# A change to a kernel

A Trainium2 kernel in raw Bass. Each change is traced through the code before it is run; then its result is given, and at the end why.

## The inputs

From the reference program:

~~~python
D_MODEL = 2048
BATCH = 1
SEQ = 256
DEPTH = 2
GRID_W = 64
CTX_LEN = 256
D_MIX = D_MODEL
D_CONV = D_MIX // 4
D_LRU = D_MIX // 4
HEAD_DIM = 128
N_Q_HEADS = (D_MIX // 2) // HEAD_DIM
N_KV_HEADS = 2
GQA_GROUP = N_Q_HEADS // N_KV_HEADS
D_ATTN = N_Q_HEADS * HEAD_DIM
D_KV = N_KV_HEADS * HEAD_DIM
CONV_WIDTH = 31
LRU_CONV_WIDTH = 4
LRU_BLOCKS = 8
LRU_BLOCK = D_LRU // LRU_BLOCKS
LRU_C = 8.0
WINDOW = 128
Q_BLOCK = 128
ROPE_BASE = 10000.0
EPS = 1e-6
OFF_LRU_X = 0
OFF_K = OFF_LRU_X + D_LRU
OFF_V = OFF_K + D_KV
OFF_MEM_END = OFF_V + D_KV
OFF_CONV_GLU = OFF_MEM_END
OFF_CONV_GATE = OFF_CONV_GLU + 2 * D_CONV
OFF_LRU_GATE = OFF_CONV_GATE + D_CONV
OFF_Q = OFF_LRU_GATE + D_LRU
OFF_ATTN_GATE = OFF_Q + D_ATTN
D_IN = OFF_ATTN_GATE + D_ATTN
kernel_name = "hybrid_conv_rglru_swa_prefix_dit"
_drawn_inputs = setup_inputs
def setup_inputs(seed: int = 0) -> dict:
    key = jax.random.key(seed)
    ks = jax.random.split(key, 24)
    f32 = jnp.float32
    def nrm(k, shape, s):
        return jax.random.normal(k, shape, f32) * s
    a0 = jax.random.uniform(ks[20], (DEPTH, 2, D_LRU), f32, 0.9, 0.999)
    return {
        "x": nrm(ks[0], (BATCH, SEQ, D_MODEL), 1.0),
        "c": nrm(ks[1], (BATCH, D_MODEL), 1.0),
        "ctx": nrm(ks[2], (BATCH, CTX_LEN, D_MODEL), 1.0),
        "c_ctx": nrm(ks[3], (D_MODEL,), 1.0),
        "norm_g": 1.0 + nrm(ks[4], (DEPTH, D_MODEL), 0.02),
        "w_ada": nrm(ks[5], (DEPTH, D_MODEL, 3 * D_MODEL), 0.5 * D_MODEL ** -0.5),
        "b_ada": nrm(ks[6], (DEPTH, 3 * D_MODEL), 0.02),
        "w_in": nrm(ks[7], (DEPTH, D_MODEL, D_IN), D_MODEL ** -0.5),
        "dw_w": nrm(ks[8], (DEPTH, CONV_WIDTH, D_CONV), CONV_WIDTH ** -0.5),
        "dw_b": nrm(ks[9], (DEPTH, D_CONV), 0.02),
        "ln_g": 1.0 + nrm(ks[10], (DEPTH, D_CONV), 0.02),
        "ln_b": nrm(ks[11], (DEPTH, D_CONV), 0.02),
        "pw_w": nrm(ks[12], (DEPTH, D_CONV, D_CONV), D_CONV ** -0.5),
        "pw_b": nrm(ks[13], (DEPTH, D_CONV), 0.02),
        "lru_conv_w": nrm(ks[14], (DEPTH, 2, LRU_CONV_WIDTH, D_LRU), LRU_CONV_WIDTH ** -0.5),
        "lru_conv_b": nrm(ks[15], (DEPTH, 2, D_LRU), 0.02),
        "lru_w_r": nrm(ks[16], (DEPTH, 2, LRU_BLOCKS, LRU_BLOCK, LRU_BLOCK), LRU_BLOCK ** -0.5),
        "lru_b_r": nrm(ks[17], (DEPTH, 2, D_LRU), 0.02),
        "lru_w_i": nrm(ks[18], (DEPTH, 2, LRU_BLOCKS, LRU_BLOCK, LRU_BLOCK), LRU_BLOCK ** -0.5),
        "lru_b_i": nrm(ks[19], (DEPTH, 2, D_LRU), 0.02),
        "lru_lam": jnp.log(a0) - jnp.log1p(-a0),
        "attn_sink": nrm(ks[21], (DEPTH, N_Q_HEADS), 1.0),
        "w_out": nrm(ks[22], (DEPTH, D_MIX, D_MODEL), D_MIX ** -0.5),
        "final_g": 1.0 + nrm(ks[23], (D_MODEL,), 0.02),
    }
def setup_inputs(seed=0):
    import zlib
    import numpy as np
    out = dict(_drawn_inputs(seed))
    spreads = {}
    factors = {'ctx': 2.679,
     'norm_g': 8.0,
     'b_ada': 3.052,
     'dw_b': 8.0,
     'ln_g': 8.0,
     'ln_b': 8.0,
     'pw_b': 8.0,
     'lru_conv_b': 5.924,
     'lru_b_r': 8.0,
     'lru_b_i': 8.0,
     'attn_sink': 8.0,
     'final_g': 2.881}
    for name, (base, spread) in spreads.items():
        noise = np.random.default_rng([zlib.crc32(name.encode()), seed]).standard_normal(out[name].shape)
        drawn = base * np.exp(spread * noise) if base else spread * noise
        out[name] = __import__('jax').numpy.asarray(drawn.astype(out[name].dtype))
    for name, factor in factors.items():
        out[name] = (out[name] * factor).astype(out[name].dtype)
    return out
~~~

## The kernel

This version passes the check below. Parts that the changes do not touch are left out, as marked.

~~~python
from contextlib import ExitStack
import numpy as np
import concourse.bass as bass
from concourse import mybir
F32 = mybir.dt.float32
F32R = mybir.dt.float32r
ACT = mybir.ActivationFunctionType
ALU = mybir.AluOpType
AX = mybir.AxisListType
P = 128
D = 2048
DT = D // P
LAT, CTX = 256, 256
TOK = LAT + CTX
LAYERS = 2
HD = 128
HEADS, KV_HEADS, GROUP = 8, 2, 4
SCALE = HD ** -0.5
QB = 128
# ... lines 20 to 24 left out
ADA_KINDS = 3
SHIFT, SCL, GATE = range(3)
# ... lines 27 to 33 left out
BLOCKS = [[("x", t) for t in range(CT)] + first + REST for first in (KV + GLU, GLU + KV)]
NB = len(BLOCKS[0])
B_OUT = NB - DT
B_Q = BLOCKS[0].index(("q", 0))
COLUMN = {"x": 0, "k": 512, "v": 768, "a": 1024, "b": 1536, "cg": 2048, "lg": 2560, "q": 3072, "ag": 4096}
BOTH = "xkv"
OPEN = [7, 4]
SIDE = 4
QT = DT // 4
CK = 2
CHUNKS = DT // CK
FRONT = 4
# ... lines 46 to 52 stand in the diff
LRU_TAPS = [[7, 8, 10, 12], [4, 6, 9, 11]]
LRU_MM = [[8, 10, 12, 14], [6, 9, 11, 13]]
LRU_ROOT = [[9, 11, 13, 15], [7, 10, 12, 14]]
LRU_SCAN = [[10, 12, 14, 16], [8, 11, 13, 15]]
CONV_AT = [12, 8]
CONV_TAPS = [[4, 3, 2, 3, 3, 4, 3, 3, 3, 3, 4, 3, 3, 3, 3, 3, 3, 3, 3, 3],
             [1, 1, 2, 0, 6, 7, 6, 5, 1, 2, 3, 2, 1, 3, 2, 4, 4, 1, 2, 3, 3, 3]]
LN_SUM, LN_VAR, LN_ACT = [32, 31], [33, 33], [34, 34]
# ... lines 61 to 68 stand in the diff
KV_SPLIT = 18
SPLIT = (0,)
ROW_GATES = (0,)
ROPE_AT = [{9: 4, 10: 5, 17: 16, 18: 17, 19: 18, 20: 19, 25: 24, 26: 25, 27: 26, 28: 27},
           {13: 12, 14: 13, 17: 16, 18: 17, 19: 18, 20: 19, 25: 24, 26: 25, 27: 26, 28: 27}]
def groups(l):
    if l == 0:
        out, s = {}, 22
        for kv in range(KV_HEADS):
            for ctx in (False, True):
                for qb in range(2):
                    out[s] = (kv, qb, ctx)
                    s += 2
        return out
    return {s: (kv, qb, False) for s, (kv, qb) in zip(LAST_GROUPS, ((0, 0), (0, 1), (1, 0), (1, 1)))}
FIRST = [("c", DT * 2), ("ones", P),
         ("norm_g", LAYERS * DT), ("final_g", DT), ("b_ada", LAYERS * ADA_KINDS * DT),
         ("dw_b", LAYERS * CT), ("ln_g", LAYERS * CT), ("ln_b", LAYERS * CT), ("pw_b", LAYERS * CT),
         ("lcw", LAYERS * 2 * CT * LTAPS), ("lcb", LAYERS * 2 * CT), ("b_r", LAYERS * 2 * CT),
         ("b_i", LAYERS * 2 * CT), ("lam", LAYERS * 2 * CT), ("sink", LAYERS * HEADS)]
# ... lines 89 to 128 left out
def stream():
    plan, gates = ada_plan(), gate1_plan()
    s = []
    for g in range(GROUPS):
        first, chunks = ada0(g), [("chunk", c) for c in group_chunks(g)]
# ... lines 134 to 153 left out
class Counts:
# ... lines 155 to 162 left out
    def up(self, name, *key, by=1):
        s = self.sem(name)
        self.n[name] += by
        self.marks[(name, *key)] = self.n[name]
        return s, by
    def at(self, name, *key):
        return self.sem(name), self.known[(name, *key)] if self.known else 1
    def ago(self, name, n=0):
        return self.sem(name), self.n[name] - n
def program(nc, io, known):
    ctx = ExitStack()
    with ctx:
        def sb(name, shape, dt=F32):
            return ctx.enter_context(nc.sbuf_tensor(name, shape, dt))
        def both(name, shape):
            base = nc.sbuf_base
            return sb(name, shape), nc.alloc_sbuf_tensor_at(name + "_r", shape, F32R, offset=base)
        def pb(name, shape):
            return ctx.enter_context(nc.psum_tensor(name, shape, F32))
# ... lines 182 to 189 stand in the diff
        wl = sb("w_lo", [P, 4, DT // 2 * P], F32R)
        T, TR = both("T", [P, 8, TOK])
        glu = sb("glu", [P, CT, 2, PAD + LAT + PAD])
        qreg = sb("qreg", [P, HEADS * TOK])
        kv, kv_lo = both("kv", [P, KV_HEADS * TOK + 4 * KV_HEADS * HD])
        bd, bd_r = both("bd", [P, 2, 2 * CT, P])
        kv_hi = bd_r[:, :, :, :].rearrange("p g n c -> p (g n c)")
        tbuf = sb("tbuf", [P, TOK])
        lnr = sb("lnr", [P, TOK])
        cstat = sb("cstat", [P, c_at(DT - 1) + 32])
        adasb = lnr
        small = sb("small", [P, N_SMALL])
        der = sb("der", [P, LAYERS * (2 * 2 * CT + 2 * CT + HEADS)])
        ada = sb("ada", [P, LAYERS, 2, ADA_KINDS * DT])
        A = sb("A", [P, LAYERS, 2, DT])
        st = sb("stats", [P, 6, 4])
        eps = sb("eps", [P, 1])
        rounded = sb("rounded", [P, 3, P], F32R)
        tiny = sb("tiny", [P, 3, 32])
        pick = sb("pick", [P, 64])
# ... lines 210 to 212 left out
        psS = pb("psum_scores", [P, 4, TOK])
# ... lines 214 to 220 left out
        at = {}
# ... lines 222 to 228 left out
        norm_g = at["norm_g"].rearrange("p (l k) -> p l k", l=LAYERS)
        b_ada = at["b_ada"].rearrange("p (l k) -> p l k", l=LAYERS)
# ... lines 231 to 238 left out
        s4n, s4 = cut(LAYERS * 2 * CT), cut(LAYERS * 2 * CT)
        lnhg, lnhb = cut(LAYERS * CT), cut(LAYERS * CT)
        nsink = cut(LAYERS * HEADS)
        C = Counts(nc, ctx, known)
        STREAM = stream()
        where = {s: i for i, s in enumerate(STREAM)}
        PLAN, GATES = ada_plan(), gate1_plan()
        GLOB = LAYERS * NB
        opened = where["w", OPEN[0]]
        beside_ring = [k for b, tiles in SCALE_ON_DVE.items() if b > SCALE_RING for k in tiles]
# ... lines 249 to 255 stand in the diff
            elif item[0] == "chunk":
                SLOT.append(CHUNK_SLOTS[item[1] % 2])
            else:
                SLOT.append(ADA0_SLOTS[n % len(ADA0_SLOTS)])
                n += 1
        def arrived(item):
            i = where[item]
            return C.sem(f"raw{SLOT[i]}"), 16 * SLOT[:i + 1].count(SLOT[i])
        def slot(i):
            if SLOT[i] < NRAW:
                return raw[:, SLOT[i], :]
            if SLOT[i] == GLU_SLOT:
                return glu[:, :, :, :].rearrange("p t s w -> p (t s w)")[:, 0:DT * P]
            if SLOT[i] == KV_SLOT:
                return kv[:, :]
            if SLOT[i] == BD_SLOT:
                return bd[:, :, :, :].rearrange("p g n c -> p (g n c)")
            return qreg[:, (SLOT[i] - Q_SLOTS[0]) * DT * P:(SLOT[i] - Q_SLOTS[0] + 1) * DT * P]
        def last_of(n):
            return max(i for i in range(opened) if SLOT[i] == n)
# ... lines 276 to 306 left out
        def bank(gb):
            l, b = divmod(gb, NB)
            if 6 <= b < OPEN[l]:
                return psM[:, :]
            return psS[:, b - 2, :] if 2 <= b < OPEN[l] else pB[gb % 2][:, :]
        def k_tile(b, i):
            return (i + CT) % DT if b >= B_OUT else i
        def y_parts(l):
            return slice(0, TOK) if l == 0 else slice(LAT, TOK)
        def y_at(l, b):
            if l == 0:
                return [CT - 1] if b == B_OUT else []
            if b == B_OUT:
                return list(range(CT))
            if l and b in (B_OUT - 3, B_OUT - 2):
                half = (DT - CT) // 2
                return list(range(CT + (b - B_OUT + 3) * half, CT + (b - B_OUT + 4) * half))
            return []
# ... lines 325 to 332 stand in the diff
            return qreg[:, i * DT * P:(i + 1) * DT * P]
        def Yv(l, m):
            return Y[:, m, :] if l == 0 else Y[:, m, LAT:TOK]
        def segs(ap):
            return ap.rearrange("p (s t) -> p s t", t=LAT)
# ... lines 338 to 341 left out
        def final_parts():
            return [(sum(FINAL[:i]), n) for i, n in enumerate(FINAL)]
        def squares(l):
            return (2, 3) if l else (0, 1, 2, 3)
        def lru_x(t, d):
            m = 8 + 4 * (t % 2) + 2 * d
            return Y[:, m:m + 2, LAT:TOK]
# ... lines 349 to 355 left out
        def conv_taps(l, b):
# ... lines 357 to 360 left out
            first = sum(plan[:b - CONV_AT[l]])
# ... lines 362 to 374 left out
        def _(sp):
            sp.dma_start(small[:, 0:N_FIRST], io["small"][:, 0:N_FIRST]).then_inc(*C.up("small_in", by=16))
# ... lines 377 to 379 left out
            sp.dma_start(T[:, 5, 0:3 * P], io["exact"]).then_inc(*C.up("exact_in", by=16))
            def gate_weights(l):
                sp.wait_ge(*(C.at("bd_zero", l) if l not in ROW_GATES else used(last_of(BD_SLOT))))
                for g in range(2):
                    for j in range(2):
                        side, part = (64 * (g ^ j), 0) if l in ROW_GATES else (64 * j, g)
                        sp.dma_start(bd[64 * j:64 * j + 64, part, :, side:side + 64],
                                     io["lru_w"][l, g, j]).then_inc(*C.up("bd_in", l, g, j, by=16))
            def residual(m):
                if m < 2:
                    sp.wait_ge(*C.at("att_out", 0, max(groups(0))))
                else:
                    sp.wait_ge(*C.at("evac_dve", B_OUT + m - 2))
                sp.dma_start(T[:, m % 2, :], io["xT"][:, m, :]).then_inc(*C.up(f"xs{m % 2}", m, by=16))
            def turn(l, s):
# ... lines 395 to 398 left out
                sp.wait_ge(*C.at("evac_act", l * NB + b))
                if n >= 2:
                    sp.wait_ge(*C.at("rope", l, *BLOCKS[l][order[n - 2]]))
                elif l:
                    sp.wait_ge(*C.at("ln_n", 0, CT - 1))
                    sp.wait_ge(*C.at("ada_tp", 1, GATE))
                if l == 0:
                    for step, items in PLAN.items():
                        for rows in items:
                            if step < s and rows[2] == DT - 1:
                                sp.wait_ge(*C.at("ada_tp", *rows[:2]))
# ... lines 410 to 415 left out
            for i, item in enumerate(STREAM):
                freed = None
                if SLOT[i] in SLOT[:i]:
                    freed = i - 1 - SLOT[:i][::-1].index(SLOT[i])
                    sp.wait_ge(*used(freed))
# ... lines 421 to 426 left out
                elif item[0] == "chunk":
                    src = io["w_blocks"][0:OPEN[0], :, item[1] * CK * P:(item[1] + 1) * CK * P].rearrange("b p c -> p b c")
                    dst = dst[:, 0:OPEN[0] * CK * P].rearrange("p (b c) -> p b c", b=OPEN[0])
                elif item[0] == "open":
# ... lines 431 to 433 left out
                elif item[0] == "ada0":
                    kind, c, g = item[1:]
                    k0, n = group_k(c)
                    rows, cols, at0 = D // n, n * P, kind * D + k0 * P
                    src = io["w_ada"][0, g * rows:(g + 1) * rows, at0:at0 + cols].rearrange("(j p) c -> p j c", p=P)
                    dst = dst.rearrange("p (j c) -> p j c", c=cols)
                elif item[0] == "pw":
                    src = io["pw"][item[1]]
# ... lines 442 to 451 stand in the diff
                    src = io["w_ada"][l, k * P:(k + 1) * P, kind * D:(kind + 1) * D]
                sp.dma_start(dst, src).then_inc(C.sem(f"raw{SLOT[i]}"), 16)
                if item == ("chunk", 1):
                    sp.dma_start(small[:, N_FIRST:N_SMALL], io["small"][:, N_FIRST:N_SMALL]
                                 ).then_inc(*C.up("later_in", by=16))
                if item == ("w", OPEN[0] + 1):
# ... lines 458 to 470 stand in the diff
        @block.gpsimd
        def _(pool):
            nc.gpsimd.memset(cstat[:, :], 0.0).then_inc(*C.up("cstat_zero"))
            nc.gpsimd.memset(eps[:, :], EPS).then_inc(*C.up("eps_set"))
            nc.gpsimd.memset(pick[:, :], 0.0).then_inc(*C.up("pick_zero"))
            pool.wait_ge(*C.at("pick_zero"))
# ... lines 477 to 483 stand in the diff
                        pool.wait_ge(*used(last_of(slot_of_q)))
                if l:
                    pool.wait_ge(*C.at("ada_mm", 1, SCL, DT - 1))
                nc.gpsimd.memset(lrux[:, :, :, :], 0.0).then_inc(*C.up("lrux_zero", l))
# ... lines 488 to 493 stand in the diff
            def ada_mm(l, kind, k):
                pe.wait_ge(*arrived(("ada", l, kind, k)))
                w = raw_of(("ada", l, kind, k))
                if k == 0:
                    pe.wait_ge(*(C.at("ada_out", *before(l, kind)) if (l, kind) != (0, GATE) else C.at("ada0_sum", SHIFT, GROUPS - 1)))
                for j in range(4):
                    last = mm(psA[32 * j:32 * j + 32, :], cstat[:, c_at(k):c_at(k) + 32], w[:, j * TOK:(j + 1) * TOK],
                              start=(k == 0), stop=(k == DT - 1), tile_position=(0, 32 * j))
                last.then_inc(*C.up("ada_mm", l, kind, k))
            def scale_sum():
                pe.wait_ge(*C.at("pick_set"))
                pe.wait_ge(*C.at("scale_acc", DT - 1, 1))
                for i in range(2):
                    for j in range(4):
                        last = mm(psA[32 * j:32 * j + 32, :], pick[:, 32 - i:64 - i], scale_part(i)[:, j * TOK:(j + 1) * TOK],
                                  start=False, stop=(i == 1), tile_position=(0, 32 * j))
                last.then_inc(*C.up("ada_mm", 1, SCL, DT - 1))
            def gate_sum():
                pe.wait_ge(*C.at("ada_out", 1, SCL))
                pe.wait_ge(*C.at("gate_acc", DT - 1))
                for j in range(4):
                    last = mm(psA[32 * j:32 * j + 32, :], ones[:, 0:32], kv[:, j * TOK:(j + 1) * TOK],
                              start=True, stop=True, tile_position=(0, 32 * j))
                last.then_inc(*C.up("ada_mm", 1, GATE, DT - 1))
# ... lines 518 to 520 left out
            def ada_tp(l, kind):
                pe.wait_ge(*C.at("ada_rows", l, kind))
                for j in range(4):
                    last = nc.tensor.transpose(psA[:, j * P:(j + 1) * P], adasb[:, j * P:(j + 1) * P], ident)
                last.then_inc(*C.up("ada_tp", l, kind))
            def ada0_mm(kind, c, g):
# ... lines 527 to 531 left out
                for r in range(4):
                    j = 2 * (4 * g + r) if tiles == CK else 4 * g + r
                    o = c_at(j) - (4 if kind == SHIFT else 0)
                    last = mm(psA[32 * r:32 * r + 32, :], cstat[:, o:o + 32], w[:, r * TOK:(r + 1) * TOK],
                              start=(kind == SCL and g == 0), stop=(kind == SHIFT and g == tiles - 1),
                              tile_position=(0, 32 * r))
                last.then_inc(*C.up("ada0_mm", kind, c, g))
            def ada0_tp(c):
                pe.wait_ge(*C.at("ada0_rows", c))
                for j in range(4):
                    last = nc.tensor.transpose(psA[:, j * P:(j + 1) * P], T[:, 6, j * P:(j + 1) * P], ident)
                last.then_inc(*C.up("ada0_tp", c))
            def rms_mm(l):
                n = TOK if l < LAYERS else LAT
                if l == 0:
                    pe.wait_ge(*C.at("rms_add", l, DT - 1))
                    mm(psS[:, 0, 0:n], ones, T[:, 4, 0:n], start=True, stop=True).then_inc(*C.up("rms_mm", l))
# ... lines 549 to 553 left out
                mm(psS[:, 0, 0:n], ones, T[:, squares(l)[(DT - 1) % 2], 0:n], start=False, stop=True).then_inc(*C.up("rms_mm", l))
# ... lines 555 to 561 left out
            def mm_group(g):
                step = 0
                tp, steps = beside(g)
                for c, front in [(c, front) for c in group_chunks(g) for front in (True, False)]:
                    u = chunk_unit(c, front)
                    pe.wait_ge(*C.at("lo", u))
                    for i in range(CK):
                        k = c * CK + i
                        if front:
                            pe.wait_ge(*C.at("h_lo", 0, k, 1))
                        for n, b in enumerate(chunk_blocks(front)):
                            if k == 0 and b == 2:
                                pe.wait_ge(*C.at("rms_std", 0))
                            ps = bank(b)
                            at = (n * CK + i) * P
                            hi, lo = wh[:, u % 4, at:at + P], wl[:, u % 4, at:at + P]
                            mm(ps, hi, hh[:, k, :], start=(k == 0), stop=False)
                            mm(ps, hi, hl[:, k, :], start=False, stop=False)
                            last = mm(ps, lo, hh[:, k, :], start=False, stop=(k == DT - 1))
                            if i == CK - 1 and b == chunk_blocks(front)[-1]:
                                last.then_inc(*C.up("mm", u))
# ... lines 583 to 589 left out
            def quarter_products(quarter, pair, i, t=slice(0, TOK)):
                k = quarter * QT + i
                u = quarter_unit(quarter, pair)
                for c, b in enumerate((2 * pair, 2 * pair + 1)):
                    ps = bank(NB + b)
                    at = (c * QT + i) * P
                    hi, lo = wh[:, u % 4, at:at + P], wl[:, u % 4, at:at + P]
                    mm(ps[:, t], hi, hh[:, k, t], start=(k == 0 and t.start == 0), stop=False)
                    mm(ps[:, t], hi, hl[:, k, t], start=False, stop=False)
                    last = mm(ps[:, t], lo, hh[:, k, t], start=False, stop=(k == DT - 1))
                if i == QT - 1 and t.stop == TOK:
                    last.then_inc(*C.up("mm", u))
            def mm_first_quarter():
                for pair in range(SIDE // 2):
                    pe.wait_ge(*C.at("lo", quarter_unit(0, pair)))
                for b in range(2):
                    pe.wait_ge(*released(NB + b - 2))
                for s in range(2):
                    for i in range(QT):
                        pe.wait_ge(*C.at("h_lo", 1, i, s))
# ... lines 610 to 613 left out
            def mm_quarter(quarter, pair):
                pe.wait_ge(*C.at("lo", quarter_unit(quarter, pair)))
                for i in range(QT):
                    if pair == 0:
                        pe.wait_ge(*C.at("h_lo", 1, quarter * QT + i, 1))
                    quarter_products(quarter, pair, i)
            def mm_half(gb, j, s=None):
                l, b = divmod(gb, NB)
                n = width(l, b)
                ps = bank(gb)
                u = unit(l, b, j)
                pe.wait_ge(*C.at("lo", u))
                if j == 0 and b == PW_AT + 1:
                    pe.wait_ge(*C.at("pw_out", l, CT - 2))
                elif j == 0 and b >= OPEN[l] and s != 1:
                    pe.wait_ge(*released(gb - 2 if b - 2 >= OPEN[l] else l * NB + b % 2))
                slot = u % 4
                t = y_parts(l) if b >= B_OUT else slice(0, n)
                cols = slice(0, n)
                if s is not None:
                    t = cols = tokens(s)
                if s == 1 and j == 0:
                    pe.wait_ge(*C.at("evac_lat", gb))
                for i in range(DT // 2):
                    at = j * DT // 2 + i
                    k = k_tile(b, at)
# ... lines 640 to 649 stand in the diff
                if s != 0:
                    last.then_inc(*C.up("mm", u))
                elif j:
                    last.then_inc(*C.up("mm_lat", gb))
            def misc_free(l):
# ... lines 655 to 658 left out
            def lru_mm(l, t):
# ... lines 660 to 666 left out
                for d in range(2):
                    for j in range(2):
                        if l in ROW_GATES:
                            rows = slice(64 * j, 64 * j + 64)
                            last = mm(psS[:, 2 * d + j, :], bd[rows, 0, d * CT + t, :], lru_x(t, d)[rows, :, :],
                                      start=True, stop=True, tile_position=(64 * j, 0))
                        else:
                            last = mm(psS[:, 2 * d + j, :], bd[:, j, d * CT + t, :], lru_x(t, d), start=True, stop=True)
                last.then_inc(*C.up("lru_mm", l, t))
            def scores(l, s):
# ... lines 677 to 688 left out
                if l in SPLIT:
                    k_hi, k_lo = (x[:, kv * TOK:(kv + 1) * TOK] for x in (kv_hi, kv_lo))
                    first = LAT if isctx else 0
                    for g in range(GROUP):
                        q_hi, q_lo = (TR[:, 4 + i, g * QB:(g + 1) * QB] for i in range(2))
                        ps = psS[:, g, first:TOK]
                        mm(ps, q_hi, k_hi[:, first:TOK], start=True, stop=False)
                        mm(ps, q_hi, k_lo[:, first:TOK], start=False, stop=False)
                        last = mm(ps, q_lo, k_hi[:, first:TOK], start=False, stop=isctx)
                        if not isctx:
                            far = (1 - qb) * QB
                            last = mm(psS[:, g, far:far + QB], rounded[:, 0, :], rounded[:, 1 + qb, :],
                                      start=False, stop=True)
                else:
                    t0 = (LAT if isctx else 0) + qb * QB
                    for g in range(GROUP):
                        qt = q[:, GROUP * kv + g, t0:t0 + QB]
                        if isctx:
                            last = mm(psS[:, g, LAT:TOK], qt, kT[:, kv, LAT:TOK], start=True, stop=True)
                        else:
                            mm(psS[:, g, :], qt, kT[:, kv, :], start=True, stop=False)
                            far = (1 - qb) * QB
                            last = mm(psS[:, g, far:far + QB], rounded[:, 0, :], rounded[:, 1 + qb, :],
                                      start=False, stop=True)
                last.then_inc(*C.up("scores", l, s))
                scores_free.append(s)
            def p_tp(l, s):
                isctx = groups(l)[s][2]
                for g in range(GROUP):
                    pe.wait_ge(*C.at("probs", l, s, g))
                    for kt in range(2 if isctx else 0, 4):
                        last = nc.tensor.transpose(psS[:, g, kt * P:(kt + 1) * P], T[:, g, kt * P:(kt + 1) * P], ident)
                    last.then_inc(*C.up("p_tp", l, s, g))
            def pv(l, s):
                kv, qb, isctx = groups(l)[s]
                if l in SPLIT:
                    pe.wait_ge(*C.at("p_lo", l, s, GROUP - 1))
                    pe.wait_ge(*C.at("kv_lo", l, 1))
                    first = 2 if isctx else 0
                    for kt in range(first, 4):
# ... lines 729 to 732 left out
                        last = mm(psS[:, 0, :], v_lo, TR[:, 4 + kt, :], start=False, stop=(kt == 3))
                else:
                    pe.wait_ge(*C.at("pT", l, s, GROUP - 1))
                    pe.wait_ge(*C.at("v_out", l, KV_HEADS - 1))
                    first = 2 if isctx else 0
                    for kt in range(first, 4):
                        last = mm(psS[:, 0, :], v[:, kt, kv * HD:(kv + 1) * HD], T[:, 4 + kt, :],
                                  start=(kt == first), stop=(kt == 3))
                last.then_inc(*C.up("pv", l, s))
# ... lines 742 to 747 left out
            def pw_mm(l, m):
# ... lines 749 to 757 left out
                for k in range(CT):
                    if m == 0:
                        pe.wait_ge(*C.at("ln_y", l, k))
                    last = mm(pw_bank(l, m)[:, 0:n], w[:, m, k, :], Yv(l, k), start=(k == 0), stop=(k == CT - 1))
# ... lines 762 to 778 left out
            for gb in range(GLOB):
# ... lines 780 to 809 left out
                if b and BLOCKS[l][b - 1][0] == "v":
# ... lines 811 to 813 left out
                    for kt in range(4):
                        last = nc.tensor.transpose(psM[:, kt * P:(kt + 1) * P], tbuf[:, kt * P:(kt + 1) * P], ident)
# ... lines 816 to 838 left out
        def _(act):
            fn = nc.scalar.activation
            def hi(u):
                item, cols = source(u)
# ... lines 843 to 873 left out
            def scaled(m):
# ... lines 875 to 884 left out
            def rms_std(l):
# ... lines 886 to 913 left out
            def evac(gb):
# ... lines 915 to 919 left out
                ps = bank(gb)[:, 0:n]
# ... lines 921 to 989 left out
                    act.wait_ge(*C.at("pv", l, max(x for x in groups(l) if x < s)))
# ... lines 991 to 1009 left out
                    act.wait_ge(*C.at("pv", l, max(x for x in groups(l) if x < s)))
# ... lines 1011 to 1021 left out
                    act.wait_ge(*C.at("pv", l, max(x for x in groups(l) if x < s)))
# ... lines 1023 to 1156 left out
        def _(dve):
            V = nc.vector
            stt = V.scalar_tensor_tensor
# ... lines 1160 to 1164 left out
            def lo(u):
                item, cols = source(u)
# ... lines 1167 to 1170 left out
            def ada0_out(c):
# ... lines 1172 to 1175 left out
                for kind in (SCL, SHIFT):
                    parts = bass.AP(whole.tensor, whole.offset + (4 if kind == SHIFT else 0),
# ... lines 1178 to 1199 left out
            def scale_acc(k):
# ... lines 1201 to 1205 left out
                        V.tensor_scalar(scale_part(i), w, c, None, ALU.mult).then_inc(*C.up("scale_acc", k, i))
# ... lines 1207 to 1219 left out
            def ada_out(l, kind):
                dve.wait_ge(*C.at("ada_tp", l, kind))
                cols = psA[:, :].rearrange("p (q j r) -> p q j r", q=4, j=4)
# ... lines 1223 to 1235 left out
            def h_lo_half(l, k, i):
                w = tokens(i)
                dve.wait_ge(*C.at("h_hi", l, k, i))
                stt(hl[:, k, w], T[:, k % 2, w], ada[:, l, i, SHIFT * DT + k:SHIFT * DT + k + 1],
                    hh[:, k, w].bitcast(F32), ALU.add, ALU.subtract).then_inc(*C.up("h_lo", l, k, i))
# ... lines 1241 to 1243 left out
            def h_lo(l, k):
                for i in range(2):
                    h_lo_half(l, k, i)
            def h_list(items):
                for n, (k, i) in enumerate(items):
                    if k < 2:
                        dve.wait_ge(*(C.ago("evac_dve") if i else C.ago("evac_lat")))
                    else:
                        dve.wait_ge(*C.at("h_lo", 1, k - 2, i))
# ... lines 1253 to 1256 left out
            def rms_add_half(m, s):
# ... lines 1258 to 1260 left out
                V.tensor_tensor(T[:, 4, w], T[:, 4, w], T[:, squares(1)[m % 2], w], ALU.add).then_inc(*C.up("rms_add", 1, m, s))
            def rstd_half(s):
                dve.wait_ge(*C.at("rms_std", 1, s))
                V.reciprocal(tbuf[:, tokens(s)], tbuf[:, tokens(s)]).then_inc(*C.up("rstd", 1, s))
                dve.wait_ge(*C.ago("rstd"))
# ... lines 1266 to 1281 left out
            def rstd(l):
                n = TOK if l < LAYERS else LAT
                dve.wait_ge(*C.at("rms_std", l))
                V.reciprocal(tbuf[:, 0:n], tbuf[:, 0:n]).then_inc(*C.up("rstd", l))
                dve.wait_ge(*C.ago("rstd"))
            def h_chunk(c):
                k = c * CK
                if k:
                    dve.wait_ge(*C.at("h_lo", 0, k - 1, 1))
# ... lines 1291 to 1295 left out
            def h_quarter(quarter):
                for k in range(quarter * QT, (quarter + 1) * QT):
                    dve.wait_ge(*C.at("h_lo", 1, k - 2, 1))
# ... lines 1299 to 1309 left out
            def evac(gb):
# ... lines 1311 to 1313 left out
                ps = bank(gb)[:, 0:n]
                if kind == "a":
# ... lines 1316 to 1318 left out
                    stt(glu_in(l, i), segs(tbuf[:, 0:n]), 1.0, segs(ps), ALU.add, ALU.mult).then_inc(*C.up("evac_dve", gb))
                elif kind == "ag":
                    dve.wait_ge(*C.at("gate_tanh", gb))
                    stt(Yv(l, 8 + i), Yv(l, 8 + i), 1.0, ps, ALU.add, ALU.mult).then_inc(*C.up("evac_dve", gb))
                elif kind in ("lg", "cg"):
                    dve.wait_ge(*C.at("gate_tanh", gb))
                    stt(tbuf[:, 0:n], tbuf[:, 0:n], 1.0, ps, ALU.add, ALU.mult).then_inc(*C.up("gated", gb))
                    dve.wait_ge(*C.ago("gated"))
                    if kind == "lg":
                        stt(Yv(l, 4 + i), tbuf[:, 0:n], 0.5, Yv(l, 4 + i), ALU.mult, ALU.mult
                            ).then_inc(*C.up("evac_dve", gb))
                    else:
                        dve.wait_ge(*C.at("pw_out", l, i))
                        if i == 0:
                            dve.wait_ge(*C.at("pw_mm", l, CT - 1))
                        stt(segs(Yv(l, i)), segs(tbuf[:, 0:n]), 0.5, glu_in(l, i), ALU.mult, ALU.mult
                            ).then_inc(*C.up("evac_dve", gb))
                elif kind == "out":
# ... lines 1337 to 1346 stand in the diff
                        stt(Y[:, i, w], ps[:, w], ada[:, l, s, GATE * DT + i:GATE * DT + i + 1], old, ALU.mult, ALU.add
                            ).then_inc(*C.up("evac_dve", gb))
            def rope(l, b):
                kind, i = BLOCKS[l][b]
                x = rope_of(l, b)
                turned = turned_of(l, b)
                n = list(ROPE_AT[l].values()).index(b)
                dve.wait_ge(*C.at(f"turned{n % 2}", l, kind, i, P - 32))
                V.tensor_tensor(turned, turned, sin, ALU.mult).then_inc(*C.up("rope_t", l, kind, i))
                V.tensor_tensor(x, x, cos, ALU.mult).then_inc(*C.up("rope_c", l, kind, i))
                dve.wait_ge(*C.ago("rope_t"))
                dve.wait_ge(*C.ago("rope_c"))
                V.tensor_tensor(x, x, turned, ALU.add).then_inc(*C.up("rope", l, kind, i))
            def taps(l, t):
                if t == 0:
                    dve.wait_ge(*C.ago("h_lo"))
# ... lines 1363 to 1365 left out
                for k in range(LTAPS):
                    for d in range(2):
# ... lines 1368 to 1374 left out
                        else:
                            dve.wait_ge(*C.ago("taps", 1))
                            stt(out, x, lcw[:, c, k:k + 1], out, ALU.mult, ALU.add).then_inc(*C.up("taps", l, t, d))
            def lru_v(l, t):
                for d in range(2):
                    dve.wait_ge(*C.at("lru_a2", l, t, d))
                    stt(q[:, d, :], q[:, d, :], 1.0, T[:, 4 * d + 1, :], ALU.add, ALU.mult).then_inc(*C.up("lru_v", l, t, d))
# ... lines 1382 to 1385 left out
            def lru_scan(l, t):
                for d in range(2):
                    dve.wait_ge(*C.at("lru_sq", l, t, d))
                    dve.wait_ge(*C.ago("lru_g"))
                    V.tensor_tensor(T[:, 4 * d + 2, :], T[:, 4 * d + 2, :], q[:, d, :], ALU.mult
                                    ).then_inc(*C.up("lru_b", l, t, d))
                dve.wait_ge(*C.ago("lru_b", 1))
# ... lines 1393 to 1395 left out
                dve.wait_ge(*C.ago("lru_b"))
                V.tensor_tensor_scan(r[:, ::-1], T[:, 7, ::-1], T[:, 6, ::-1], 0.0, ALU.mult, ALU.add
                                     ).then_inc(*C.up("lru_scan", l, t))
                dve.wait_ge(*C.ago("lru_scan", 1))
                V.tensor_tensor_scan(f[:, 0:LAT], T[:, 3, 0:LAT], T[:, 2, 0:LAT], f[:, TOK - 1:TOK], ALU.mult, ALU.add
                                     ).then_inc(*C.up("lru_scan", l, t))
                dve.wait_ge(*C.ago("lru_scan"))
                n = TOK if l == 0 else LAT
                V.tensor_tensor(Yv(l, 4 + t), f[:, 0:n], r[:, 0:n], ALU.add).then_inc(*C.up("lru_h", l, t))
            def conv(l, pairs):
                for t, k in pairs:
# ... lines 1407 to 1409 left out
                    if k == 0:
                        dve.wait_ge(*C.ago("evac_dve"))
                        V.tensor_scalar(out, x, dwh[:, c:c + 1], at["dw_b"][:, l * CT + t:l * CT + t + 1], ALU.mult,
                                        ALU.add).then_inc(*C.up("conv", l, t, k))
                    else:
                        dve.wait_ge(*C.ago("conv", 1))
                        stt(out, x, dwh[:, c:c + 1], out, ALU.mult, ALU.add).then_inc(*C.up("conv", l, t, k))
            def ln_add(l, stage):
# ... lines 1418 to 1420 left out
                for t in range(1, CT):
                    if stage == "ln_sum":
                        x, y = Yv(l, t), Yv(l, 0)
                        dve.wait_ge(*C.ago("conv" if t == 1 else "ln_add"))
                    else:
                        x, y = (glu_in(l, t), glu_in(l, 0)) if l == 0 else (glu[:, t, 0, PAD:PAD + LAT], glu[:, 0, 0, PAD:PAD + LAT])
                        dve.wait_ge(*C.at("ln_sq", l, t))
                        if t > 1:
                            dve.wait_ge(*C.ago("ln_add"))
                    V.tensor_tensor(acc, y if t == 1 else acc, x, ALU.add).then_inc(*C.up("ln_add", l, stage))
            def split_kv(l):
                for part in range(2):
                    w = slice(part * KV_HEADS * TOK, (part + 1) * KV_HEADS * TOK)
                    dve.wait_ge(*C.at("kv_hi", l, part))
                    V.tensor_tensor(kv_lo[:, w], kv[:, w], kv_hi[:, w].bitcast(F32), ALU.subtract
                                    ).then_inc(*C.up("kv_lo", l, part))
# ... lines 1437 to 1486 left out
            for dst, src, f in ((s4, tiny[:, 2, 0:n], 4.0), (s4n, tiny[:, 2, 0:n], -4.0),
                                (hbr, at["b_r"], 0.5), (hbi, at["b_i"], 0.5), (lnhg, at["ln_g"], 0.5),
                                (lnhb, at["ln_b"], 0.5), (nsink, sink, -1.0)):
                V.tensor_scalar(dst, src, f, None, ALU.mult).then_inc(*C.up("derived"))
            for m in range(DT):
                rms_add(0, m)
            for gb in range(GLOB):
                l, b = divmod(gb, NB)
                if b == 0:
                    if l == 0:
# ... lines 1497 to 1504 left out
                        V.tensor_scalar(dwh, at["dw_w"], 0.5, None, ALU.mult).then_inc(*C.up("derived"))
                        V.tensor_reduce(st[:, 0, 0:1], perm, axis=AX.X, op=ALU.add).then_inc(*C.up("derived"))
                        dve.wait_ge(*C.ago("derived"))
                        V.tensor_scalar(sin, sin, st[:, 0, 0:1], -1.0, ALU.mult, ALU.mult).then_inc(*C.up("derived"))
                        dve.wait_ge(*C.ago("derived"))
# ... lines 1510 to 1568 left out
                if b == LN_SUM[l]:
                    n = width(l, b)
                    dve.wait_ge(*C.at("ln_sum", l))
                    for t in range(CT):
                        stt(Yv(l, t), psM[:, 0:n], -1.0 / (CT * P), Yv(l, t), ALU.mult, ALU.add).then_inc(*C.up("ln_c", l, t))
                    ln_add(l, "ln_var")
                if b == LN_VAR[l]:
                    n = width(l, b)
                    dve.wait_ge(*C.at("ln_std", l))
                    V.reciprocal(lnr[:, 0:n], lnr[:, 0:n]).then_inc(*C.up("ln_rstd", l))
                    dve.wait_ge(*C.ago("ln_rstd"))
                    for t in range(CT):
                        V.tensor_tensor(Yv(l, t), Yv(l, t), lnr[:, 0:n], ALU.mult).then_inc(*C.up("ln_n", l, t))
                if b == LN_ACT[l]:
                    for t in range(CT):
                        dve.wait_ge(*C.at("ln_z", l, t))
                        stt(segs(Yv(l, t)), glu_in(l, t), 1.0, segs(Yv(l, t)), ALU.add, ALU.mult).then_inc(*C.up("ln_y", l, t))
                if l and b != B_OUT:
                    y_lo(l, b)
                if b > B_OUT and gb != GLOB - 1:
                    rms_add(l + 1, b - B_OUT - 1)
# ... lines 1590 to 1602 stand in the diff
    perm = np.zeros((P, P), np.float32)
    for m in range(P):
        perm[m + 32 if m % 64 < 32 else m - 32, m] = -1.0 if m % 64 < 32 else 1.0
    half = HD // 2
    inv = np.float32(10000.0) ** (-np.arange(0, half, 2, dtype=np.float32) / np.float32(half))
# ... lines 1608 to 1614 left out
def _lay_out(x, c, ctx, c_ctx, norm_g, w_ada, b_ada, w_in, dw_w, dw_b, ln_g, ln_b, pw_w, pw_b, lru_conv_w,
             lru_conv_b, lru_w_r, lru_b_r, lru_w_i, lru_b_i, lru_lam, attn_sink, w_out, final_g):
    def cols(a):
# ... lines 1618 to 1620 left out
    small.update(
        c=np.stack([c[0].reshape(DT, P).T, c_ctx.reshape(DT, P).T], axis=2), norm_g=cols(norm_g), final_g=cols(final_g),
# ... lines 1623 to 1659 left out
~~~

## The check

Each version is built for the chip and then run in the instruction-level simulator with its race detector on. The run must end, and the outputs must be finite and agree with the reference within bounds. A version can fail by a data race, a semaphore race, a deadlock, NaN or inf, wrong values, a read of memory that it has not written, or a refusal by the build. The simulator fills memory that was never written with NaN and refuses most reads of bytes that still belong to an earlier tile.

## Change 1, to the kernel above

~~~diff
--- before.py
+++ after.py
@@ -46,7 +46,8 @@
 SPAN = (1, 1, 1, 1, 1, 1, 1, 1)
 GROUPS = len(SPAN)
 XPART = 2
-FINAL = (2, 4, 4, 4, 2)
+FINAL = (2, 4, 5, 3, 2)
+ON_POOL = 3
 HALF = DT // 2 * P
 BRIDGE = [14, 4, 6, 8]
 SPLIT_FROM = NB - 2
@@ -61,8 +62,7 @@
 PW_AT = 35
 LAST_GROUPS = [22, 25, 29, 32]
 GATE1_AT = 39
-SCALE_ON_DVE = {36: [4], 37: [5], 42: [6], 43: [7], 44: [8], 45: [9], 46: [10], 47: [11], 48: [12],
-                49: [13], 50: [14], 51: [15]}
+SCALE_ON_DVE = {36: [8], 37: [9], 40: [10], 42: [11], 44: [12], 46: [13], 48: [14], 50: [15]}
 SCALE_RING = 39
 SCALE_SUM = NB - 4
 TP_LAG = [1, 2]
@@ -182,8 +182,8 @@
         NRAW = 3
         GLU_SLOT, Q_SLOTS, KV_SLOT, BD_SLOT = NRAW, (NRAW + 1, NRAW + 2), NRAW + 3, NRAW + 4
         ADA0_SLOTS, CHUNK_SLOTS = (*range(NRAW), GLU_SLOT, KV_SLOT, BD_SLOT), Q_SLOTS
-        parts = sb("h_parts", [P, 2, DT, TOK], F32R)
-        hh, hl = parts[:, 0, :, :], parts[:, 1, :, :]
+        hh = sb("h_hi", [P, DT, TOK], F32R)
+        hl = sb("h_lo", [P, DT, TOK], F32R)
         Y = sb("Y", [P, DT, TOK])
         raw = sb("raw", [P, NRAW, DT * P])
         wh = sb("w_hi", [P, 4, DT // 2 * P], F32R)
@@ -249,7 +249,7 @@
         SLOT, n, ringed = [], 0, 0
         for i, item in enumerate(STREAM):
             if item[0] == "scale" and item[1] in beside_ring:
-                SLOT.append((GLU_SLOT, BD_SLOT)[beside_ring.index(item[1]) % 2])
+                SLOT.append(GLU_SLOT)
             elif i >= opened:
                 SLOT.append(ringed % NRAW)
                 ringed += 1
@@ -325,8 +325,6 @@
         def done_before(l, b):
             last = PLAN.get(b - 1, []) if l == 0 else PLAN[NB] if b == OPEN[l] else []
             return [a[:2] for a in last if a[2] == DT - 1]
-        def apart(l, b):
-            return l == 1 and B_OUT <= b < NB - 1
         def width(l, b):
             return TOK if l == 0 or BLOCKS[l][b][0] in BOTH else LAT
         def scale_part(i):
@@ -442,10 +440,8 @@
                 elif item[0] == "gate":
                     src = io["w_ada"][1, item[1] * P:(item[1] + 1) * P, GATE * D:(GATE + 1) * D]
                 elif item[0] == "scale":
-                    if item[1] == beside_ring[0]:
+                    if beside_ring and item[1] == beside_ring[0]:
                         sp.wait_ge(*C.at("evac_dve", BLOCKS[0].index(("cg", CT - 1))))
-                    elif item[1] == beside_ring[1]:
-                        sp.wait_ge(*C.at("pv", 0, max(groups(0))))
                     src = io["w_ada"][1, item[1] * P:(item[1] + 1) * P, SCL * D:(SCL + 1) * D]
                 else:
                     l, kind, k = item[1:]
@@ -458,13 +454,13 @@
                     gate_weights(0)
                 if head and not head[0]:
                     turn(*head)
-                if item == ("open", 0):
+                if item == ("w", B_OUT + 4):
                     gate_weights(1)
                 if item[0] == "w" and 0 <= item[1] - B_OUT - 2 < DT - 2:
                     residual(item[1] - B_OUT - 2)
                 elif item[0] == "open" and item[1] < 2:
                     residual(DT - 2 + item[1])
-            for m, n in final_parts():
+            for m, n in sorted(final_parts(), key=lambda part: part[0] in (11,)):
                 sp.wait_ge(*C.at("final", m))
                 sp.dma_start(io["out"][:, m:m + n, :], Y[:, m:m + n, 0:LAT]).then_inc(*C.up("stored", by=16))
             sp.wait_ge(*C.ago("stored"))
@@ -477,7 +473,7 @@
             nc.gpsimd.memset(pick[:, 32:33], 1.0).then_inc(*C.up("pick_set"))
             for l in range(LAYERS):
                 if l:
-                    pool.wait_ge(*C.at("scale_acc", beside_ring[-1 - len(beside_ring) % 2], 1))
+                    pool.wait_ge(*C.at("pv", l - 1, max(groups(l - 1))))
                     nc.gpsimd.memset(bd[:, :, :, :], 0.0).then_inc(*C.up("bd_zero", l))
                 else:
                     for slot_of_q in Q_SLOTS:
@@ -488,6 +484,13 @@
                 if l == 0:
                     pool.wait_ge(*used(last_of(GLU_SLOT)))
                 nc.gpsimd.memset(glu[:, :, :, :], 0.0).then_inc(*C.up("glu_zero", l))
+            pool.wait_ge(*C.at("rstd_copy"))
+            for m, n in final_parts()[ON_POOL:]:
+                for k in range(m, m + n):
+                    pool.wait_ge(*C.at("scaled", k))
+                nc.gpsimd.tensor_tensor(Y[:, m:m + n, 0:LAT], Y[:, m:m + n, LAT:TOK],
+                                        tbuf[:, LAT:TOK].unsqueeze(1).to_broadcast([P, n, LAT]), ALU.mult
+                                        ).then_inc(*C.up("final", m))
         @block.tensor
         def _(pe):
             mm = nc.tensor.matmul
@@ -640,10 +643,6 @@
                     if b == B_OUT:
                         pe.wait_ge(*C.at("y_lo", l, k))
                     hi, lo = wh[:, slot, i * P:(i + 1) * P], wl[:, slot, i * P:(i + 1) * P]
-                    if apart(l, b):
-                        mm(segs(ps), hi, parts[:, :, k, t], start=(at == 0), stop=(at == DT - 1))
-                        last = mm(ps[:, cols], lo, hh[:, k, t], start=False, stop=(at == DT - 1), skip_group_check=True)
-                        continue
                     mm(ps[:, cols], hi, hh[:, k, t], start=(at == 0), stop=False)
                     mm(ps[:, cols], hi, hl[:, k, t], start=False, stop=False)
                     last = mm(ps[:, cols], lo, hh[:, k, t], start=False, stop=(at == DT - 1))
@@ -1337,10 +1336,6 @@
                     dve.wait_ge(*C.at("mm", unit(0, gb, 1)))
                     if l == 0:
                         dve.wait_ge(*C.at(f"xs{i % 2}", i))
-                    if apart(l, b):
-                        stt(Y[:, i, 0:LAT], bank(gb)[:, LAT:TOK], ada[:, l, 0, GATE * DT + i:GATE * DT + i + 1],
-                            Y[:, i, 0:LAT], ALU.mult, ALU.add).then_inc(*C.up("low_part", gb))
-                        dve.wait_ge(*C.ago("low_part"))
                     for s in range(n // LAT):
                         w = slice(s * LAT, (s + 1) * LAT)
                         old = T[:, i % 2, w] if l == 0 else Y[:, i, w]
@@ -1590,13 +1585,16 @@
                 if l == 0:
                     for k in SCALE_ON_DVE.get(b, []):
                         scale_acc(k)
-            rstd(LAYERS)
+            dve.wait_ge(*C.at("rms_std", LAYERS))
+            V.reciprocal(psS[:, 1, 0:LAT], tbuf[:, 0:LAT]).then_inc(*C.up("rstd", LAYERS))
+            dve.wait_ge(*C.ago("rstd"))
+            V.tensor_copy(tbuf[:, LAT:TOK], psS[:, 1, 0:LAT]).then_inc(*C.up("rstd_copy"))
             dve.wait_ge(*C.ago("evac_dve"))
-            for m, n in final_parts():
+            for m, n in final_parts()[:ON_POOL]:
                 for k in range(m, m + n):
                     dve.wait_ge(*C.at("scaled", k))
                 V.tensor_tensor(Y[:, m:m + n, 0:LAT], Y[:, m:m + n, LAT:TOK],
-                                tbuf[:, 0:LAT].unsqueeze(1).to_broadcast([P, n, LAT]), ALU.mult).then_inc(*C.up("final", m))
+                                psS[:, 1, 0:LAT].unsqueeze(1).to_broadcast([P, n, LAT]), ALU.mult).then_inc(*C.up("final", m))
         return dict(C.marks)
 def _tables():
     ident = np.eye(P, dtype=np.float32)
~~~

### Trace

**Step 1. Inventory.**
- `FINAL` becomes (2, 4, 5, 3, 2), and `ON_POOL = 3` is new.
- `SCALE_ON_DVE` now holds tiles 8 to 15 at blocks 36, 37, 40, 42, 44, 46, 48, 50.
- `parts` is split into `hh` and `hl`, both F32R.
- Scale tiles beside the ring all take `GLU_SLOT`; `BD_SLOT` is no longer used for them.
- `apart` is removed.
- The second beside-ring wait (`pv`) on sp is dropped, and the first is guarded.
- `gate_weights(1)` moves from `("open", 0)` to `("w", B_OUT + 4)`.
- Output stores are sorted so that part 11 goes last.
- The `bd` memset for layer 1 waits on `pv` instead of `scale_acc`.
- Pool gains a final multiply that increments `final`.
- The `apart` matmul arm and the `low_part` evacuation are removed.
- The DVE tail puts the reciprocal in `psS[:, 1, 0:LAT]`, copies it to `tbuf[:, LAT:TOK]`, and multiplies only the first three parts.

**Step 2. `hh`, `hl` and `apart`.** Two tensors of DT*TOK*4 = 32768 bytes replace one of 65536 bytes per partition, so the space is equal. The fused matmul read both through `parts[:, :, k, t]`. The remaining arm issues hi·hh, hi·hl and lo·hh on `ps[:, cols]`, with start at `at == 0` and stop on the last lo product. All three products are present. The evacuation reads `ps[:, w]` for `n // LAT` = 1 part at l = 1, so the low columns need no addition. The wait on `low_part` left together with its only printed increment. Nothing is lost here.

**Step 3. Scale tiles.** `SCALE_RING` is 39, so `beside_ring` = [10, 11, 12, 13, 14, 15]. Tiles 8 and 9 go through the ring. Tile 10 waits for `evac_dve` of the last cg block, the last reader of layer 0's `glu`. Tile 11 finds its slot in `SLOT[:i]` and waits `used(freed)` for tile 10; tile 15 does the same for tile 14. Could sp block on tile 11 before it loads the weights that block 40 needs? The placement of scale items in `stream()` is left out. The old table reused each of two slots every two blocks, and the new one reuses one slot every two blocks, so the cadence is equal. Whether tile 10 sits ahead of a weight that the cg block needs cannot be read. Tiles 4 to 7 must come through `ada_plan`, also left out. No printed line shows a fault.

**Step 4. `bd` in layer 1.** `kv_hi` is a view of `bd_r`, and layer 0's attention reads it. Pool waits `C.at("pv", 0, max(groups(0)))`; the groups run over 22, 24, ..., 36, so it is `pv` of 36. No scale tile now lands in `bd`, so that wait covers the last PE read. sp then waits `C.at("bd_zero", 1)` before the DMAs of `gate_weights(1)`.

Can the earlier place hang sp? The cycle would need `pv` 36 to depend on a weight behind item ("w", B_OUT + 4). The counts in `COLUMN` give 40 blocks before out, so B_OUT = 40 and the item is 44, well after group 36. Pool has only layer 0 work before the memset. No cycle appears.

**Step 5. `glu` in layer 1.** Before its memset, Pool waits `C.at("ada_mm", 1, SCL, DT - 1)`. `scale_sum` makes that increment after `scale_acc(15, 1)`, the last read of the GLU slot. Dropping the old BD wait does not disturb that chain.

**Step 6. The new reciprocal.** Its input is `tbuf[:, 0:LAT]`, ordered by `rms_std`. Its output is 256 fp32 in PSUM bank 1 of `psS`, and one row of 512 fp32 is one bank. The final sum is in bank 0, read by ScalarE. Bank 1's scores, transposes and block 3 results lie far earlier in layer 1, ahead of the output blocks that `rms_mm` depends on. The fp32 write is legal, since VectorE may write 4-byte dtypes to PSUM.

DVE waits `C.ago("rstd")` before the copy, which closes the same-engine read after write. The three DVE multiplies have one PSUM input each, `psS[:, 1, 0:LAT]`, within the one-PSUM-input limit in the Trainium skill's page on PSUM.

**Step 7. Pool's operands.** The output is `Y[:, m:m+n, 0:LAT]`, and the inputs are `Y[:, m:m+n, LAT:TOK]` and `tbuf[:, LAT:TOK]`. All are SBUF, so the rule that GpSimd cannot touch PSUM holds; the copy exists for it. Pool waits `rstd_copy` and `scaled` for each k: 11, 12, 13, then 14, 15. The parts are (0,2), (2,4), (6,5), (11,3), (14,2), totalling 16 tiles. DVE writes tiles 0 to 10 and Pool 11 to 15, so the writes are disjoint. The data side closes on `pool.wait_ge(*C.at("scaled", k))`.

**Step 8. The semaphore `final`.** `up` does `s = self.sem(name)` and `self.n[name] += by`: the semaphore and the count go by name, and the key only labels a mark. Pool's block is traced before DVE's, so the marks are:
- Pool: part 11 → 1, part 14 → 2.
- DVE: part 0 → 3, part 2 → 4, part 6 → 5.

Both engines raise the same semaphore. sp's order is 0, 2, 6, 14, 11, with waits of 3, 4, 5, 2, 1.

Is any store early? Pool gives at most 2. Value 3 therefore needs at least one DVE increment, so part 0 is done; 4 needs two, so part 2 is done; 5 needs all. The last two waits follow a full count. By counting, the stored bytes are right on every schedule.

Which increment meets the wait for 3? With Pool finished first, it is DVE's increment for part 0. With Pool late, DVE's increment for part 6 meets it. With one Pool part done, it is DVE's increment for part 2, or Pool's own if that comes later. Pool's multiplies and DVE's are ordered only by `rstd_copy` before Pool's first one. After that, neither engine waits on the other.

**Step 9. Does any line order the two increment streams?** Before its multiplies DVE waits `evac_dve` and `scaled`; Pool waits `rstd_copy` and `scaled`. Neither names `final`. Before the change DVE alone raised `final`. The mark 3 is assigned to DVE's part 0 although DVE's first increment may bring the value only to 1. The wait for 3 can thus be met by different increments, and so can the wait for 4.

**Step 10. Weighing.** Steps 2 and 4 to 7 close on printed lines. Step 3 leaves the stream placement unseen. The finding is step 8: `final` is raised by two unordered engines and waited on at intermediate values. Data values and store order survive by counting, so wrong values or a data race are unlikely. A detector that refuses waits which different increments can meet should object at `sp.wait_ge(*C.at("final", m))` for m = 0. The structure exists on every schedule. What remains is that a detector might accept counted joins, which would let the version pass. The forecast is a semaphore race on `final`.

Verdict before the run: it fails with a semaphore race (chance of passing: 27 in 100).

### Result

The version failed with a semaphore race.

~~~text
SemaphoreRace: SP (I-656) waits for semaphore $137 final >= 3, which can be met by DVE (I-12145) (incremented it to 1), DVE (I-12150) (incremented it to 2), DVE (I-12156) (incremented it to 3) and also by DVE (I-12145) (incremented it to 1), Pool (I-687) (incremented it to 4), Pool (I-690) (incremented it to 5): on hardware the wait may pass after either.
~~~

## Trying a fix

Step 8 found it: `final >= 3` can be met by DVE's three increments, or by DVE I-12145 plus Pool I-687 and I-690, whose labels 4 and 5 are the run's totals. The two producers need separate semaphores, with each store waiting on its own producer's.

~~~diff
--- before.py
+++ after.py
@@ -462,5 +462,5 @@
                     residual(DT - 2 + item[1])
             for m, n in sorted(final_parts(), key=lambda part: part[0] in (11,)):
-                sp.wait_ge(*C.at("final", m))
+                sp.wait_ge(*C.at("final_pool" if m >= final_parts()[ON_POOL][0] else "final", m))
                 sp.dma_start(io["out"][:, m:m + n, :], Y[:, m:m + n, 0:LAT]).then_inc(*C.up("stored", by=16))
             sp.wait_ge(*C.ago("stored"))
@@ -491,5 +491,5 @@
                 nc.gpsimd.tensor_tensor(Y[:, m:m + n, 0:LAT], Y[:, m:m + n, LAT:TOK],
                                         tbuf[:, LAT:TOK].unsqueeze(1).to_broadcast([P, n, LAT]), ALU.mult
-                                        ).then_inc(*C.up("final", m))
+                                        ).then_inc(*C.up("final_pool", m))
         @block.tensor
         def _(pe):
~~~

DVE's parts 0, 2 and 6 now mark `final` 1, 2 and 3; Pool's parts 11 and 14 mark `final_pool` 1 and 2. Each semaphore has one in-order producer, so every wait counts a fixed prefix. SP's wait for 2 before its wait for 1 is harmless. One more semaphore is used. The main risk is a second fault behind this late one, perhaps in left-out lines, but the run had already reached the final multiplies. Chance of passing: 90 in 100.

The patched version passed the check.

The pass confirms that `final` and `final_pool`, each raised by one engine, clear the check, and that no later fault was hiding; the patched version was not run on a chip. The patch cures the fault: each store waits on its own producer's count. It adds no order between DVE and Pool and keeps Pool's share of the multiplies and SP's store order, at the price of one more semaphore.

## Why change 1 failed

The rule is the message's own: a wait for a count is refused when two different sets of increments can meet it. Where every increment is 1, as here, an increment that the wait did not count is safe only when it is ordered after the wait or after the increments counted, and Pool's and DVE's were ordered neither way. Before the change one engine raised `final`, so each mark had one possible set.

On a chip, by the code's arithmetic (not run): Pool gives at most 2, so 3, 4 and 5 need at least one, two and three DVE increments, and VectorE's queue is strict FIFO. Parts 0, 2 and 6 are finished before their stores, and the later waits follow a full count of 5. Only the checker objects.

The trace in hindsight. Step 8 decided it: it listed the marks 1 to 5 and asked which increment meets the wait for 3. Step 9 showed that no printed line orders the two engines. Both hold.

Step 3 rested on left-out stream placement, and its remark on tiles 4 to 7 was a guess. The patched version keeps those lines, so the pass settles that doubt for the check, as it does the moved `gate_weights(1)`, the `bd` memset and the PSUM reciprocal. Step 10's doubt, whether the checker accepts a counted join at an intermediate value, is settled by the message: it refused the wait for 3.

To carry over. When part of a loop moves to a second engine and keeps its semaphore name, list every increment with its assigned count and ask whether another set of unordered increments can reach each waited value, even where the data comes out right by counting.
